# A change to a kernel

A Trainium2 kernel in raw Bass. Each change is traced through the code before it is run; then its result is given, and at the end why.

## The inputs

From the reference program:

~~~python
D_MODEL = 1024
BATCH = 1
SEQ = 512
DEPTH = 1
CHUNK = 64
EPS = 1e-6
ATTN_HEADS = 16
ATTN_KV_HEADS = 4
HEAD_DIM = 64
WINDOW = 128
WINDOW_CHUNKS = WINDOW // CHUNK
ROPE_THETA = 10000.0
Q_W = ATTN_HEADS * HEAD_DIM
KV_W = ATTN_KV_HEADS * HEAD_DIM
SSD_INNER = 2 * D_MODEL
SSD_HEAD_DIM = 64
SSD_HEADS = SSD_INNER // SSD_HEAD_DIM
SSD_GROUPS = 4
SSD_HPG = SSD_HEADS // SSD_GROUPS
SSD_STATE = 128
SSD_CONV = 4
BC_W = SSD_GROUPS * SSD_STATE
SSD_CONV_DIM = SSD_INNER + 2 * BC_W
D_FF = 2816
FFN_CONV = 3
IN_WIDTHS = (Q_W, KV_W, KV_W, SSD_INNER, SSD_CONV_DIM, SSD_HEADS, D_MODEL, D_MODEL)
D_IN = sum(IN_WIDTHS)
kernel_name = "hybrid_swa_sink_ssd_convffn_block"
_drawn_inputs = setup_inputs
def setup_inputs(seed: int = 0) -> dict:
    key = jax.random.key(seed)
    ks = jax.random.split(key, 24)
    nrm = lambda k, shape, scale: jax.random.normal(k, shape, jnp.float32) * scale
    gain = lambda k, n: 1.0 + nrm(k, (DEPTH, n), 0.05)
    dt0 = jnp.exp(jax.random.uniform(ks[6], (DEPTH, SSD_HEADS), jnp.float32,
                                     math.log(1e-3), math.log(1e-1)))
    offsets = jax.random.randint(ks[1], (BATCH, 1), 0, 4096, dtype=jnp.int32)
    return {
        "x": nrm(ks[0], (BATCH, SEQ, D_MODEL), 1.0),
        "positions": offsets + jnp.arange(SEQ, dtype=jnp.int32)[None, :],
        "mix_pre_norm": gain(ks[2], D_MODEL),
        "w_in": nrm(ks[3], (DEPTH, D_MODEL, D_IN), D_MODEL ** -0.5),
        "attn_sinks": nrm(ks[4], (DEPTH, ATTN_HEADS), 0.5),
        "ssd_conv_w": nrm(ks[5], (DEPTH, SSD_CONV, SSD_CONV_DIM), SSD_CONV ** -0.5),
        "ssd_conv_b": nrm(ks[7], (DEPTH, SSD_CONV_DIM), 0.02),
        "ssd_dt_bias": dt0 + jnp.log(-jnp.expm1(-dt0)),
        "ssd_a_log": jnp.log(jax.random.uniform(ks[8], (DEPTH, SSD_HEADS), jnp.float32, 1.0, 16.0)),
        "ssd_d": 1.0 + nrm(ks[9], (DEPTH, SSD_HEADS), 0.05),
        "ssd_norm": gain(ks[10], SSD_INNER),
        "w_attn_out": nrm(ks[11], (DEPTH, Q_W, D_MODEL), Q_W ** -0.5),
        "w_ssd_out": nrm(ks[12], (DEPTH, SSD_INNER, D_MODEL), SSD_INNER ** -0.5),
        "w_out": nrm(ks[13], (DEPTH, D_MODEL, D_MODEL), D_MODEL ** -0.5),
        "mix_post_norm": gain(ks[14], D_MODEL),
        "ffn_pre_norm": gain(ks[15], D_MODEL),
        "w_up": nrm(ks[16], (DEPTH, D_MODEL, 2 * D_FF), D_MODEL ** -0.5),
        "ffn_conv_w": nrm(ks[17], (DEPTH, FFN_CONV, 2 * D_FF), FFN_CONV ** -0.5),
        "ffn_conv_b": nrm(ks[18], (DEPTH, 2 * D_FF), 0.02),
        "w_down": nrm(ks[19], (DEPTH, D_FF, D_MODEL), D_FF ** -0.5),
        "ffn_post_norm": gain(ks[20], D_MODEL),
    }
def setup_inputs(seed=0):
    import zlib
    import numpy as np
    out = dict(_drawn_inputs(seed))
    spreads = {}
    factors = {'attn_sinks': 8.0, 'ffn_conv_b': 3.464}
    for name, (base, spread) in spreads.items():
        noise = np.random.default_rng([zlib.crc32(name.encode()), seed]).standard_normal(out[name].shape)
        drawn = base * np.exp(spread * noise) if base else spread * noise
        out[name] = __import__('jax').numpy.asarray(drawn.astype(out[name].dtype))
    for name, factor in factors.items():
        out[name] = (out[name] * factor).astype(out[name].dtype)
    return out
~~~

## The kernel

This version passes the check below. Parts that the changes do not touch are left out, as marked.

~~~python
from contextlib import ExitStack
import concourse.bass as bass
from concourse import mybir
F32 = mybir.dt.float32
F32R = mybir.dt.float32r
I32 = mybir.dt.int32
ALU = mybir.AluOpType
ACT = mybir.ActivationFunctionType
AX_X = mybir.AxisListType.X
P = 128
EPS = 1e-6
ROPE_THETA = 10000.0
# ... lines 13 to 16 left out
def hybrid_block(nc, x, positions, mix_pre_norm, w_in, attn_sinks, ssd_conv_w, ssd_conv_b, ssd_dt_bias,
                 ssd_a_log, ssd_d, ssd_norm, w_attn_out, w_ssd_out, w_out, mix_post_norm,
                 ffn_pre_norm, w_up, ffn_conv_w, ffn_conv_b, w_down, ffn_post_norm, out):
    S, D = x.shape[1], x.shape[2]
    NT, KD = S // P, D // P
    NG = 4
    HD, QH = 64, 4
    SH = 8
    QW, KW = QH * HD, HD
    XW = SH * HD
    BLK = 2048
    QKV = QW + 2 * KW
    NH = NG * SH
    QKV0 = QKV + NH
    HALF = HD // 2
    INNER, STATE_W = NG * XW, NG * P
# ... lines 33 to 41 left out
    FF = w_down.shape[1]
    KF = FF // P
    XT = (INNER + 2 * STATE_W) // P
    KI = INNER // P
# ... lines 46 to 48 left out
    PER_G = 7
    NR1 = KI + KD + 2 * KF + FTAPS * 2 * KF - P
    N_C1 = PER_G * NG
# ... lines 52 to 59 left out
    with ctx:
        def sb(name, shape, dt=F32, where=ctx):
            return where.enter_context(nc.sbuf_tensor(name, shape, dt))
        def sem(name):
            return ctx.enter_context(nc.semaphore(name))
# ... lines 65 to 69 left out
        oT = sb("oT", [P, KD, S])
        yT = sb("yT", [P, KI, S])
        ident = sb("ident", [P, P])
        par = sb("par", [P, 2, P])
# ... lines 74 to 78 left out
        gctx = ExitStack()
# ... lines 80 to 84 left out
        tri = sb("tri", [P, P], where=gctx)
        above_f = sb("above_f", [P, P], where=gctx)
        qkv_sb = sb("qkv_sb", [P, NT, QKV0], where=gctx)
        qk_rot = sb("qk_rot", [P, NT, QW + 2 * KW], where=gctx)
        rtmp = sb("rtmp", [P, QW + KW], where=gctx)
        va = sb("va", [P, NT + 1, HD], where=gctx)
# ... lines 91 to 94 left out
        conv = sb("conv", [P, 6, S], where=gctx)
        tanh_c = sb("tanh_c", [P, 2, S], where=gctx)
        x_tok = sb("x_tok", [P, NT, XW], where=gctx)
        decay_m = sb("decay_m", [P, SH, P], where=gctx)
        c_dec = sb("c_dec", [P, SH, P], where=gctx)
        sums_bc = sb("sums_bc", [P, SH, P], where=gctx)
        grow_bc = sb("grow_bc", [P, SH, P], where=gctx)
        probs = sb("probs", [P, QH, P], where=gctx)
# ... lines 103 to 109 stand in the diff
        dec = sb("dec", [P, 3, NT, NH], where=gctx)
# ... lines 111 to 116 stand in the diff
        prow = early[:, 0:3 * P].rearrange("p (a b) -> p a b", a=3)
        nrow = early[0:KD, 3 * P:4 * P]
        posi = early[0:NT, 4 * P:5 * P].bitcast(I32)
        inv = early[:, 5 * P:5 * P + HALF]
        gctx.close()
# ... lines 122 to 124 left out
        rhi = sb("rhi", [P, KF, S], F32R)
        rlo = sb("rlo", [P, KF, S], F32R)
        gt = sb("gt", [P, 2, S])
# ... lines 128 to 133 left out
        normw = oT[:, 0:4, :].rearrange("p a b -> p (a b)").rearrange("p (w d) -> p w d", w=2)
        ps = ctx.enter_context(nc.psum_tensor("ps", [P, 8, 512], F32))
        S_ = {}
        for name in (
            "x_in0", "x_in1", "x_in2", "x_in3", "consts_in", "par_in", "par2_in", "posT_ok", "pool_c", "loaded0", "loaded1", "hi_done", "lo_done", "blk_done",
            "band_zero", "dve_chain", "pool_chain", "xsq", "rstd", "xn", "xT_mm", "u_plain", "uhi_ok", "u_ok", "u2_ok", "parT_mm", "par_ok",
            "ang_ok", "rope_tab", "hp_ok",
# ... lines 141 to 147 stand in the diff
            "up_mm", "ftap", "fconv", "ftanh", "f_ok", "fhi_ok", "flo_ok", "fpar_ok", "dn_mm", "e_sq", "e_rstd", "e_ok", "stored",
        ):
# ... lines 150 to 154 left out
        def bank(b, n=512):
            return ps[:, b, 0:n]
        def plain(t):
            return two(work[:, 2 * t:2 * t + 2, :]).rearrange("p (k c) -> p k c", k=KD)
        def tile_done(eng, G, f):
            if f % 2 == 0:
                eng.wait_ge(s["conv_mm"], G * 3 + (f // 2 + 1))
# ... lines 162 to 167 stand in the diff
        def conv_col(G, f):
            return G + INNER // P if f == 0 else G + (INNER + STATE_W) // P if f == 1 else G * 4 + f - 2
        def group_heads(G):
            return slice(G * SH, (G + 1) * SH)
        def qkv_width(G):
            return QKV if G else QKV0
        def loaded_by(i, q, per=PER_G):
            return 64 * (i * per + q // 2 + 1)
        @block.sync
        def _(sp):
            def put(n, pieces):
                if n >= 2:
                    sp.wait_ge(s["lo_done"], n - 1)
# ... lines 181 to 189 left out
            def late_parameters():
# ... lines 191 to 195 left out
                at = 0
# ... lines 197 to 293 left out
        def _(pool):
            chain = [0]
            def link(ins):
                chain[0] += 1
                ins.then_inc(s["pool_chain"], 1)
                pool.wait_ge(s["pool_chain"], chain[0])
# ... lines 300 to 317 left out
            count = [HALF + 3]
# ... lines 319 to 347 left out
            pool.tensor_scalar(w0[:, NA:2 * NA], w1[:, NA:2 * NA], -1.0, 1.5707963267948966, ALU.mult, ALU.add).then_inc(s["ang_ok"], 1)
            def root_y(G):
# ... lines 350 to 352 left out
                pool.tensor_tensor(small[:, 20:24], small[:, 20:24], small[:, 0:1].to_broadcast([P, NT]), ALU.pow).then_inc(s["root_ok"], 1)
            def group(G):
                if G:
                    root_y(G - 1)
                view = lambda b: b[:, :].rearrange("p (h d) -> p h d", h=SH)
                for t in range(NT - 1):
                    T = G * NT + t
                    pool.wait_ge(s["decay_ok"], 1)
                    pool.wait_ge(s["st_mm"], G * (NT - 1) + t)
                    pool.wait_ge(s["xdt_ok"], T + 1)
                    pool.tensor_tensor(view(xdtd), view(xdt), dec[:, 0, t, group_heads(G)].unsqueeze(2).to_broadcast([P, SH, HD]),
# ... lines 364 to 370 stand in the diff
            for G in range(NG):
                group(G)
            root_y(NG - 1)
            for k in range(KD - 2):
                pool.wait_ge(s["mg_hi"], k + 1)
                pool.tensor_tensor(ulo[:, k, :], oT[:, k, :], uhi[:, k, :].bitcast(F32), ALU.subtract).then_inc(s["mg_lo"], 1)
# ... lines 377 to 393 left out
        def _(act):
            def hi(sl, landed, n_next, width=BLK, into=None):
                act.wait_ge(loaded[sl], landed)
                if n_next is not None:
                    act.wait_ge(s["blk_done"], n_next)
                act.activation(whi[sl][:, 0:width] if into is None else into, raw[sl][:, 0:width], ACT.Copy).then_inc(s["hi_done"], 1)
# ... lines 400 to 422 left out
            act.activation(fcw[:, :, :].rearrange("p k t -> p (k t)")[:, 0:P], ps[:, 3, NR1:NR1 + P], ACT.Copy).then_inc(s["par_ok"], 1)
# ... lines 424 to 430 left out
            for h in range(2):
                rows = slice(h * HD, (h + 1) * HD)
                act.activation(skip[rows, :], hp[rows, 2, :].rearrange("p (f a) -> p f a", a=2)[:, :, h], ACT.Copy).then_inc(s["hp_ok"], 1)
            def mean_y(G):
                act.wait_ge(s["norm_mm"], G + 1)
                act.wait_ge(s["root_ok"], G)
                act.activation(small[:, 16:20], ps[:, 7, 0:NT], ACT.Copy, scale=1.0 / XW).then_inc(s["mean_ok"], 1)
            def square_y(G):
# ... lines 439 to 444 stand in the diff
                    hi(q % 2, 64 * (q // 2 + 1), G * PER_G + j, width)
                def tap(f):
                    tile_done(act, G, f)
                    at = conv_col(G, f)
                    act.activation(conv[:, f, :], bank(4 + f % 4), ACT.Identity, scale=cw[:, TAPS - 1, at:at + 1],
                                   bias=cw[:, TAPS, at:at + 1]).then_inc(s["tapped"], 1)
                def tanh(f):
                    act.wait_ge(s["conv_ok"], G * 6 + (f + 1))
                    act.activation(tanh_c[:, f % 2, :], conv[:, f, :], ACT.Tanh).then_inc(s["tanhed"], 1)
                def tok(f):
                    act.wait_ge(s["tok_mm"], G * 5 + (f + 1))
                    if f == 0:
                        act.activation(b_tok[:, :], bank(TOK_BANK[0]), ACT.Copy).then_inc(s["tok_sb"], 1)
                    else:
                        act.activation(x_tok[:, :, (f - 1) * P:f * P], bank(TOK_BANK[f]).rearrange("p (t c) -> p t c", t=NT),
                                       ACT.Copy).then_inc(s["tok_sb"], 1)
                def gains(t, half):
                    T = G * NT + t
# ... lines 463 to 466 left out
                    for h in range(4 * half, 4 * half + 4):
                        at = G * SH + h
# ... lines 469 to 475 left out
                def skip_x(f):
                    act.wait_ge(s["hp_ok"], 3)
                    act.wait_ge(s["tok_mm"], G * 5 + f + 2)
                    act.activation(conv[:, 2 + f, :], conv[:, 2 + f, :], ACT.Copy,
                                   scale=skip[:, G * 4 + f:G * 4 + f + 1]).then_inc(s["skip_ok"], 1)
# ... lines 481 to 548 left out
                for t in range(NT):
                    T = G * NT + t
                    def softmax_exp():
                        act.wait_ge(s["smx"], T + 1)
                        act.wait_ge(s["pT_mm"], T)
# ... lines 554 to 557 left out
                    def tanh_gate(f):
                        if f % 2 == 0:
                            act.wait_ge(s["z_mm"], G * 2 + f // 2 + 1)
                        else:
                            act.wait_ge(s["blk_done"], G * PER_G + 6 + f // 2)
                        if f < 2:
                            act.wait_ge(s["silu_ok"], G * 6 + 5 + f)
                        else:
# ... lines 566 to 574 stand in the diff
                        for f in range(1, 4):
                            skip_x(f)
                    if t == 2:
# ... lines 578 to 583 stand in the diff
                    act.activation(pT[:, :, :].rearrange("p h l -> p (h l)"), bank(4), ACT.Copy).then_inc(s["pT_sb"], 1)
                    if t < NT - 1:
# ... lines 586 to 608 stand in the diff
                    else:
# ... lines 610 to 625 stand in the diff
                    n = i * 6 + (N_C2 + q)
                    hi((q + 1) % 2, 64 * (i * 3 + ((N_C2 + q + 1) // 2 + 1)), n)
                    if j == 0:
                        for m in range(2):
                            if m == 0:
                                act.wait_ge(s["gb_mm"], i * 2 + (r + 1))
                            else:
                                act.wait_ge(s["blk_done"], n + 1)
                            act.wait_ge(s["so_ok"], i * 4 + 2 * r)
                            act.activation(tga[m], bank(4 + m), ACT.Tanh, scale=0.5).then_inc(s["gb_tanh"], 1)
            act.wait_ge(s["blk_done"], N_D - 2)
            for k in range(KD):
                act.wait_ge(s["so_ok"], k + 1)
                act.activation(uhi[:, k, :], oT[:, k, :], ACT.Copy).then_inc(s["mg_hi"], 1)
# ... lines 640 to 659 left out
            def h_norm(t):
                act.wait_ge(s["h_rstd"], t + 1)
                act.activation(two(work[:, 2 * t:2 * t + 2, :]), resid[:, t, :], ACT.Copy,
                               scale=small[:, 36 + t:37 + t]).then_inc(s["hn_ok"], 1)
# ... lines 664 to 723 left out
        def _(dve):
            links = {"n": 0, "base": 0}
            def link(ins):
                links["n"] += 1
                ins.then_inc(s["dve_chain"], 1)
                dve.wait_ge(s["dve_chain"], links["base"] + links["n"])
            def lo(sl, done, width=BLK, h=None, into=None):
                dve.wait_ge(s["hi_done"], done)
                h = whi[sl][:, 0:width] if h is None else h
                dve.tensor_tensor(wlo[sl][:, 0:width] if into is None else into, raw[sl][:, 0:width], h.bitcast(F32),
                                  ALU.subtract).then_inc(s["lo_done"], 1)
            def heads(a, n, w):
                return a.unsqueeze(2).to_broadcast([P, n, w])
# ... lines 737 to 808 left out
            def gate_y(G):
                dve.wait_ge(s["zg_ok"], G * 4 + 4)
                dve.wait_ge(s["y_done"], G * NT + NT)
                for f in range(4):
                    y = yT[:, G * 4 + f, :]
                    dve.tensor_tensor(y, y, zg[:, f, :], ALU.mult).then_inc(s["gated"], 1)
            def sum_squares(G):
                dve.wait_ge(s["squared"], G * 4 + 4)
                for a, b in ((2, 3), (4, 5), (2, 4)):
                    ins = dve.tensor_tensor(conv[:, a, :], conv[:, a, :], conv[:, b, :], ALU.add)
                    if b != 4:
                        link(ins)
                    else:
                        ins.then_inc(s["sq_ok"], 1)
# ... lines 823 to 828 left out
                    dve.tensor_tensor(y, y, roots, ALU.mult).then_inc(s["yn_ok"], 1)
            def group(G):
                Q0 = PER_G * G
                sinkg = sinks[:, G * QH:(G + 1) * QH].rearrange("p (b a) -> p a b", a=2)
                def lo_next(j, width=BLK):
                    lo((Q0 + j + 1) % 2, G * PER_G + (j + 2), width)
                def taps(f):
                    dve.wait_ge(s["tapped"], G * 6 + (f + 1))
                    at = conv_col(G, f)
# ... lines 838 to 882 left out
                lo_next(4)
                taps(4)
                silu(3)
# ... lines 886 to 891 stand in the diff
                    c = slice(t * P, (t + 1) * P)
                    def gate(f):
                        dve.wait_ge(s["ztanh"], G * 4 + f + 1)
# ... lines 895 to 905 stand in the diff
                        sc = ps[:, 4:6, 0:2 * P].rearrange("p a (b k) -> p a b k", b=2)
                        mx = sm[:, 1, :].rearrange("p (a b) -> p a b", a=2)
                        if t == 0:
                            link(dve.memset(sc[0:64, :, :, 64:P], MASKED))
                        link(dve.tensor_reduce(sm[:, 0, :].rearrange("p (a b) -> p a b", a=2), sc, AX_X, ALU.max))
                        link(dve.tensor_tensor(mx, sm[:, 0, :].rearrange("p (a b) -> p a b", a=2), sinkg, ALU.max))
                        link(dve.tensor_scalar(sm[:, 2, :], sm[:, 1, :], -1.0, None, ALU.mult))
                        dve.tensor_tensor(sm[:, 3, :].rearrange("p (a b) -> p a b", a=2), sinkg, mx, ALU.subtract).then_inc(s["smx"], 1)
                    def divide():
                        dve.wait_ge(s["sexp"], (T + 1) * (QH + 1))
                        link(dve.tensor_tensor(sm[:, 2, :], sm[:, 0, :], sm[:, 3, :], ALU.add))
                        link(dve.reciprocal(sm[:, 3, :], sm[:, 2, :]))
                        dve.tensor_tensor(probs[:, :, :], probs[:, :, :], heads(sm[:, 3, :], QH, P), ALU.mult).then_inc(s["p_ok"], 1)
                    def times_dt():
                        dve.wait_ge(s["y_mm"], T)
# ... lines 921 to 995 stand in the diff
                for q in range(6):
                    r, j = divmod(q, 3)
                    n = i * 6 + (N_C2 + q)
                    lo((q + 1) % 2, n + 2)
                    if j == 2:
                        for m in range(2):
# ... lines 1002 to 1004 left out
                            else:
                                dve.wait_ge(s["blk_done"], n + 1)
# ... lines 1007 to 1009 left out
                            dve.tensor_tensor(o_, o_, gt[:, m:m + 1, :], ALU.add).then_inc(s["so_ok"], 1)
# ... lines 1011 to 1083 left out
            for t in range(NT - 1):
# ... lines 1085 to 1088 left out
                dve.scalar_tensor_tensor(out=wt, in0=wt, scalar=small[:, 48 + t:49 + t], in1=resid[:, t, :],
                                         op0=ALU.mult, op1=ALU.add).then_inc(s["e_ok"], 1)
            t = NT - 1
            for h in range(2):
                dve.wait_ge(s["e_sq"], NT + h)
                link(dve.tensor_tensor(work[:, 2 * t + h, :], bank(2 * t + h), normw[:, 1, 512 * h:512 * h + 512], ALU.mult))
            dve.wait_ge(s["e_rstd"], NT)
            for h in range(2):
                dve.scalar_tensor_tensor(out=work[:, 2 * t + h, :], in0=work[:, 2 * t + h, :], scalar=small[:, 48 + t:49 + t],
                                         in1=resid[:, t, 512 * h:512 * h + 512], op0=ALU.mult, op1=ALU.add).then_inc(s["e_ok"], 1)
        @block.tensor
# ... lines 1100 to 1113 stand in the diff
                pe.matmul(o, al, wh, start=False, stop=False)
                return pe.matmul(o, ah, wl, start=False, stop=last)
# ... lines 1116 to 1184 left out
            def products(G, t, weights, moving, first, last):
                for h in range(SH):
                    r = slice((h % 2) * HD, (h % 2 + 1) * HD)
                    ins = pe.matmul(ps[r, 2 + t % 2, (h // 2) * P:(h // 2 + 1) * P], weights[:, h * HD:(h + 1) * HD],
                                    moving[:, h, :], start=first if t == 0 else first and h < 2, stop=last if t == 0 else last and h >= SH - 2)
                return ins
            def diagonal(G, t):
                T = G * NT + t
                pe.wait_ge(s["m_ok"], T + 1)
                pe.wait_ge(s["xdt_ok"], T + 1)
                if t == 0:
                    pe.wait_ge(s["y_done"], max(T - 1, 0))
                    pe.wait_ge(s["tok_sb"], G * 5 + 1)
                products(G, t, xdt, decay_m, t == 0, True).then_inc(s["y_mm"], 1)
            def turn_p(G, t):
                pe.wait_ge(s["p_ok"], G * NT + t + 1)
                for h in range(QH):
                    ins = pe.transpose(ps[:, 4, h * P:(h + 1) * P], probs[:, h, :], ident[:, :])
                ins.then_inc(s["pT_mm"], 1)
            def weigh_values(G, t):
# ... lines 1205 to 1217 stand in the diff
                for t in range(NT):
                    ins = pe.matmul(ps[:, 7, t:t + 1], conv[:, 2, t * P:(t + 1) * P], ones[:, 0:1], start=True, stop=True)
                ins.then_inc(s["norm_mm"], 1)
            def group(G):
                Q0 = PER_G * G
                def block_ready(j):
                    pe.wait_ge(s["lo_done"], G * PER_G + (j + 1))
                    return (Q0 + j) % 2
                def before_tile(t):
# ... lines 1227 to 1230 left out
                    elif t == 2:
                        pe.wait_ge(s["y_done"], G * NT - 1)
                    else:
                        pe.wait_ge(s["y_done"], G * NT)
                for h in range(2):
# ... lines 1236 to 1238 left out
                    sl = block_ready(h)
                    wh, wl = (w[sl][:, 0:4 * qkv_width(G)].rearrange("p (k n) -> p k n", k=4) for w in (whi, wlo))
                    for t in range(NT):
# ... lines 1242 to 1245 left out
                        for k in range(4):
                            ins = tokens(bank(t, qkv_width(G)), uhi[:, 4 * h + k, c], ulo[:, 4 * h + k, c], wh[:, k, :], wl[:, k, :],
                                         h == 0 and k == 0, h == 1 and k == 3)
                        if t == NT - 1:
                            ins.then_inc(s["blk_done"], 1)
# ... lines 1251 to 1256 stand in the diff
                        elif h == 0 and t == 2:
                            weigh_values(G - 1, NT - 1)
                if G:
                    norm_sums(G - 1)
                def conv_tiles(j):
                    sl = block_ready(j)
# ... lines 1263 to 1273 stand in the diff
                            pe.wait_ge(s["conv_ok"], G * 6 + (f - 3))
                        features(4 + f % 4, sl, m, u).then_inc(s["conv_mm"] if m == 0 else s["blk_done"], 1)
                conv_tiles(2)
                pe.wait_ge(s["qkv_sb"], G * NT + NT)
# ... lines 1278 to 1289 left out
                def tok(f):
                    pe.wait_ge(s["silu_ok"], G * 6 + (1 if f == 0 else f + 2))
# ... lines 1292 to 1295 left out
                    elif f == 2:
                        pe.wait_ge(s["decay_ok"], 1)
# ... lines 1298 to 1304 stand in the diff
                def z_tile(f):
                    if f == 0:
                        pe.wait_ge(s["qkT_sb"], G * 3 + 1)
                    elif f == 1:
                        pe.wait_ge(s["tok_sb"], G * 5 + 2)
                    else:
                        pe.wait_ge(s["zg_ok"], G * 4 + f - 1)
                    sl = block_ready(5 + f // 2)
# ... lines 1313 to 1333 stand in the diff
                    for h in range(QH):
                        b, o = 4 + h % 2, (h // 2) * P
                        ins = pe.matmul(ps[:, b, o:o + P], qB[:, h, c], kB[:, c], start=True, stop=True)
                    ins.then_inc(s["s_mm"], 1)
                    if t == 0:
                        for f in range(2, 5):
# ... lines 1340 to 1362 stand in the diff
            def gate_a(i, first=False):
                n = i * 2 + N_C1
                if first:
                    pe.wait_ge(s["zg_ok"], NG * 4)
                pe.wait_ge(s["lo_done"], n + 1)
# ... lines 1368 to 1386 stand in the diff
            gate_a(0, True)
            with pe.Fori(1, NG) as i:
# ... lines 1389 to 1395 stand in the diff
                    r, j = divmod(q, 3)
                    pe.wait_ge(s["lo_done"], i * 6 + (N_C2 + q + 1))
                    if j == 0:
                        pe.wait_ge(s["gb_tanh"], i * 4 + 2 * r)
                        features(4, q % 2, 0, u).then_inc(s["gb_mm"], 1)
                        features(5, q % 2, 1, u).then_inc(s["blk_done"], 1)
                    elif j == 1:
                        pe.wait_ge(s["so_ok"], i * 4 + 2 * r)
                        y = lambda k: (rhi[:, k, :], rlo[:, k, :])
                        features(6, q % 2, 0, y, True, False)
# ... lines 1406 to 1412 stand in the diff
                def part(b, k, t, halves=range(2)):
                    wh, wl = tiles(whi[b % 2][:, :], 2), tiles(wlo[b % 2][:, :], 2)
                    c = slice(t * P, (t + 1) * P)
# ... lines 1416 to 1422 left out
                def ready(b):
                    pe.wait_ge(s["lo_done"], n0 + b + 1)
# ... lines 1425 to 1463 left out
            half = slice(0, S // 2), slice(S // 2, S)
# ... lines 1465 to 1511 left out
~~~

## The check

Each version is built for the chip and then run in the instruction-level simulator with its race detector on. The run must end, and the outputs must be finite and agree with the reference within bounds. A version can fail by a data race, a semaphore race, a deadlock, NaN or inf, wrong values, a read of memory that it has not written, or a refusal by the build. The simulator fills memory that was never written with NaN and refuses most reads of bytes that still belong to an earlier tile. The race detector takes semaphore waits and drains, with what follows from them, as order. Queue order serves between TensorE's matmuls and transposes, except in the row-tile case below; on another engine it does not order a compute instruction's write after an earlier compute instruction's read, whatever the distance. It also counts as data races, when nothing orders them, two engines on one PSUM bank and 32-partition quadrant, reads included; two matmuls from different row tiles of one tiling mode into one bank and quadrant; and two Pool instructions in which different Q7 cores both read or both write the same 16 partitions, the cores being counted from each operand's start partition. A wait on an engine's compute instruction covers its earlier compute instructions. Most reads of SBUF or PSUM bytes last written under another tensor's name are refused, padding included.

## Change 1, to the kernel above

~~~diff
--- before.py
+++ after.py
@@ -103,7 +103,6 @@
         pT = sb("pT", [P, QH, P], where=gctx)
         zg = sb("zg", [P, 4, S], where=gctx)
         ones = sb("ones", [P, P], where=gctx)
-        cb_m = sb("cb_m", [P, P], where=gctx)
         sum_s = sb("sum_s", [P, NT, NH], where=gctx)
         adt = sb("adt", [P, NT * NH], where=gctx)
         dt_s = sb("dt_s", [P, NT, NH], where=gctx)
@@ -111,6 +110,7 @@
         state = sb("state", [P, XW], where=gctx)
         xdtd = sb("xdtd", [P, XW], where=gctx)
         sm = sb("sm", [P, 4, QH], where=gctx)
+        cb_m = qkv_sb[:, :, 0:P]
         dtw = decay_m[:, 0:6, :]
         sum_rows = decay_m[:, 6:8, :]
         early = zg[:, 0:2, :].rearrange("p a b -> p (a b)")
@@ -141,7 +141,7 @@
             "qkv_mm", "qkv_sb", "roped", "va_ok", "dtabs", "dtexp", "dt_ok", "decay_mm", "decay_ok",
             "qkT_mm", "qkT_sb", "conv_mm", "tapped", "conv_ok", "tanhed", "silu_ok", "tok_mm", "tok_sb",
             "rows_ok", "rows_out", "sums_in", "grow_in", "fell", "lexp", "grown", "skip_ok", "cb_mm", "cbm_ok", "s_mm", "smx", "sexp", "p_ok", "z_mm", "ztanh", "zg_ok",
-            "m_ok", "pT_mm", "pT_sb", "y_mm", "y_done", "xdt_ok", "xdtd_ok", "st_mm", "st_ok", "gated", "squared", "sq_ok",
+            "m_ok", "pT_mm", "pT_sb", "off_mm", "scaled", "y_mm", "y_done", "xdt_ok", "xdtd_ok", "st_mm", "st_ok", "gated", "squared", "sq_ok",
             "norm_mm", "mean_ok", "root_ok", "roots_out", "roots_in", "yn_ok", "o_mm", "o_sb",
             "split_hi", "split_lo", "ga_mm", "ga_tanh", "at_mm", "at_ok", "gb_mm", "gb_tanh", "so_mm", "so_ok",
             "mg_hi", "mg_lo", "mg_lo2", "res_in", "out_mm", "d_sq", "d_rstd", "d_h", "h_sq", "h_rstd", "hn_ok", "hT_mm", "h_plain", "h_hi", "h_ok",
@@ -162,6 +162,8 @@
             else:
                 eng.wait_ge(s["blk_done"], G * PER_G + (3 + f // 2))
         TOK_BANK = (2, 1, 3, 7, 6)
+        O_ORDER = (1, 2, 3, 4, 5, 0, 6, 7)
+        Y_TILE = tuple(range(KD)) + tuple(range(2 * KD, KF)) + tuple(range(KD, 2 * KD + KI - KF))
         cw = par[:, 0, 0:NCP].rearrange("p (k t) -> p k t", k=TAPS + 1)
         root_scr = nc.dram_tensor("roots_scratch", (NG, P, NT), F32).ap()
         sum_scr = nc.dram_tensor("sum_rows_scratch", (2, P, P), F32).ap()
@@ -364,7 +366,11 @@
                                        ALU.mult).then_inc(s["xdtd_ok"], 1)
                     pool.wait_ge(s["grow_in"], 16 * (G * (NT - 1) + t + 1))
                     pool.wait_ge(s["silu_ok"], G * 6 + 2)
-                    pool.wait_ge(s["y_mm"], T + 1 if t else T)
+                    if t:
+                        pool.wait_ge(s["scaled"], G * (NT - 2) + t)
+                    else:
+                        pool.wait_ge(s["y_mm"], T)
+                        pool.wait_ge(s["lo_done"], G * PER_G + 7)
                     pool.tensor_tensor(c_dec[:, :, :], grow_bc[:, :, :],
                                        conv[:, 1, (t + 1) * P:(t + 2) * P].unsqueeze(1).to_broadcast([P, SH, P]),
                                        ALU.mult).then_inc(s["grown"], 1)
@@ -439,6 +445,8 @@
                 for f in range(4):
                     act.wait_ge(s["gated"], G * 4 + f + 1)
                     act.activation(conv[:, 2 + f, :], yT[:, G * 4 + f, :], ACT.Square).then_inc(s["squared"], 1)
+            def split_o(k):
+                act.activation(rhi[:, KD + k, :], oT[:, k, :], ACT.Copy).then_inc(s["split_hi"], 1)
             def group(G):
                 def hi_next(j, width=BLK):
                     q = PER_G * G + j + 1
@@ -566,9 +574,9 @@
                             act.wait_ge(s["zg_ok"], G * 4 + f - 1)
                         act.activation(tanh_c[:, f % 2, :], bank(f % 2), ACT.Tanh, scale=0.5).then_inc(s["ztanh"], 1)
                     if t == 0:
+                        tanh_gate(0)
                         for f in range(2, 5):
                             tok(f)
-                        tanh_gate(0)
                     softmax_exp()
                     if t == 0:
                         hi_next(5)
@@ -578,6 +586,9 @@
                         hi_next(6, 4 * QKV if G < NG - 1 else BLK)
                     if t == NT - 1:
                         hi_next(7, 4 * QKV if G < NG - 1 else BLK)
+                        if G == NG - 1:
+                            for k in O_ORDER[0:5]:
+                                split_o(k)
                     else:
                         tanh_gate(t + 1)
                     act.wait_ge(s["pT_mm"], T + 1)
@@ -586,23 +597,19 @@
                         gains(t + 1, 0)
                     act.wait_ge(s["o_mm"], T + 1)
                     act.activation(oT[:, bass.ds(G * 2, 2), t * P:(t + 1) * P],
-                                   bank(4, 2 * P).rearrange("p (f c) -> p f c", f=2), ACT.Copy, scale=0.5).then_inc(s["o_sb"], 1)
+                                   bank(6, 2 * P).rearrange("p (f c) -> p f c", f=2), ACT.Copy, scale=0.5).then_inc(s["o_sb"], 1)
                     if t < NT - 1:
                         gains(t + 1, 1)
             for G in range(NG):
                 group(G)
             act.wait_ge(s["o_sb"], NG * NT)
-            for k in range(KD):
-                act.activation(rhi[:, KD + k, :], oT[:, k, :], ACT.Copy).then_inc(s["split_hi"], 1)
+            for k in O_ORDER[5:]:
+                split_o(k)
             SN = 0
-            act.wait_ge(s["yn_ok"], KD)
-            for k in range(KD):
-                act.activation(rhi[:, k, :], yT[:, k, :], ACT.Copy, scale=par[:, 1, SN + k:SN + k + 1]).then_inc(s["split_hi"], 1)
-            square_y(NG - 1)
-            def gate_a(i, first=False):
+            def split_y(k):
+                act.activation(rhi[:, Y_TILE[k], :], yT[:, k, :], ACT.Copy, scale=par[:, 1, SN + k:SN + k + 1]).then_inc(s["split_hi"], 1)
+            def gates_a(i):
                 n = i * 2 + N_C1
-                if not first:
-                    hi(1, 64 * (i + (N_C1 // 2 + 1)), n)
                 for m in range(2):
                     if m == 0:
                         act.wait_ge(s["ga_mm"], i + 1)
@@ -610,16 +617,29 @@
                         act.wait_ge(s["blk_done"], n + 1)
                     act.wait_ge(s["at_ok"], i * 2)
                     act.activation(tga[m], bank(m), ACT.Tanh, scale=0.5).then_inc(s["ga_tanh"], 1)
-                hi(0, 64 * (i + (N_C1 // 2 + 2)), n + 1)
-            gate_a(0, True)
+            def hi_gate(i):
+                hi(0, 64 * (i + (N_C1 // 2 + 2)), i * 2 + N_C1 + 1)
+            def hi_attention(i):
+                hi(1, 64 * (i + (N_C1 // 2 + 1)), i * 2 + N_C1)
+            hi_gate(0)
+            square_y(NG - 1)
+            gates_a(0)
+            act.wait_ge(s["yn_ok"], KD)
+            for k in range(KD):
+                split_y(k)
             mean_y(NG - 1)
-            with act.Fori(1, NG) as i:
-                gate_a(i)
+            for i in range(1, NG):
+                hi_attention(i)
+                gates_a(i)
+                hi_gate(i)
+                if i == 2:
+                    act.wait_ge(s["yn_ok"], KI)
+                    for k in range(KD, KF - KD):
+                        split_y(k)
             act.wait_ge(s["at_ok"], 2 * NG)
             act.wait_ge(s["blk_done"], N_C2)
-            act.wait_ge(s["yn_ok"], KI)
-            for k in range(KD, KI):
-                act.activation(rhi[:, k, :], yT[:, k, :], ACT.Copy, scale=par[:, 1, SN + k:SN + k + 1]).then_inc(s["split_hi"], 1)
+            for k in range(KF - KD, KI):
+                split_y(k)
             with act.Fori(0, NG // 2) as i:
                 for q in range(6):
                     r, j = divmod(q, 3)
@@ -886,6 +906,9 @@
                 taps(5)
                 silu(4)
                 silu(5)
+                dve.wait_ge(s["cb_mm"], G + 1)
+                dve.tensor_tensor(cb_m, bank(6).rearrange("p (t l) -> p t l", t=NT), tri[:, :].unsqueeze(1).to_broadcast([P, NT, P]),
+                                  ALU.mult).then_inc(s["cbm_ok"], 1)
                 h8 = lambda b: b.rearrange("p (h d) -> p h d", h=SH)
                 for t in range(NT):
                     T = G * NT + t
@@ -895,11 +918,10 @@
                         dve.scalar_tensor_tensor(out=zg[:, f, :], in0=tanh_c[:, f % 2, :], scalar=1.0, in1=bank(f % 2),
                                                  op0=ALU.add, op1=ALU.mult).then_inc(s["zg_ok"], 1)
                     def masked_gains():
-                        dve.wait_ge(s["cbm_ok"], T + 1)
                         for q in range(2):
                             dve.wait_ge(s["lexp"], 2 * T + q + 1)
                             m = decay_m[:, 4 * q:4 * q + 4, :]
-                            ins = dve.tensor_tensor(m, m, cb_m[:, :].unsqueeze(1).to_broadcast([P, 4, P]), ALU.mult)
+                            ins = dve.tensor_tensor(m, m, cb_m[:, t:t + 1, :].to_broadcast([P, 4, P]), ALU.mult)
                         ins.then_inc(s["m_ok"], 1)
                     def maximum():
                         dve.wait_ge(s["s_mm"], T + 1)
@@ -921,75 +943,78 @@
                         if t == 0:
                             dve.wait_ge(s["tok_sb"], G * 5 + 5)
                         dve.tensor_tensor(h8(xdt[:, :]), h8(x_tok[:, t, :]), heads(dt_s[:, t, group_heads(G)], SH, HD), ALU.mult).then_inc(s["xdt_ok"], 1)
-                    def masked_cb():
-                        dve.wait_ge(s["cb_mm"], T + 1)
-                        dve.tensor_tensor(cb_m[:, :], bank(6, P), tri[:, :], ALU.mult).then_inc(s["cbm_ok"], 1)
-                    masked_cb()
+                    maximum()
                     if t == 0:
-                        masked_gains()
-                        maximum()
-                        times_dt()
+                        dve.wait_ge(s["cbm_ok"], G + 1)
+                    masked_gains()
+                    times_dt()
+                    divide()
+                    if t == 0:
                         gate(0)
-                        divide()
                         lo_next(5)
-                    else:
-                        maximum()
-                        masked_gains()
-                        times_dt()
-                        divide()
+                    if t == 2:
+                        lo_next(6, 4 * QKV if G < NG - 1 else BLK)
                     if t < NT - 1:
                         gate(t + 1)
-                    if t == 2:
-                        lo_next(6, 4 * QKV if G < NG - 1 else BLK)
-                    if t == NT - 1:
+                    else:
                         lo_next(7, 4 * QKV if G < NG - 1 else BLK)
+                    if 0 < t < NT - 1:
+                        dve.wait_ge(s["off_mm"], G * (NT - 1) + t)
+                        dve.tensor_tensor(h8(state[:, :]), h8(state[:, :]), heads(dec[:, 2, t, group_heads(G)], SH, HD),
+                                          ALU.mult).then_inc(s["scaled"], 1)
+                        dve.wait_ge(s["scaled"], G * (NT - 2) + t)
+                        dve.wait_ge(s["st_mm"], G * (NT - 1) + (t + 1))
+                        dve.tensor_tensor(state[:, :], state[:, :], bank(7), ALU.add).then_inc(s["st_ok"], 1)
                     dve.wait_ge(s["y_mm"], T + 1)
                     dve.wait_ge(s["skip_ok"], G * 4 + 4)
                     dve.tensor_tensor(yT[:, G * 4:G * 4 + 4, c], bank(2 + t % 2).rearrange("p (f c) -> p f c", f=4), conv[:, 2:6, c],
                                       ALU.add).then_inc(s["y_done"], 1)
-                    if t < NT - 1:
-                        dve.wait_ge(s["st_mm"], G * (NT - 1) + (t + 1))
-                        if t == 0:
-                            dve.tensor_copy(state[:, :], bank(7)).then_inc(s["st_ok"], 1)
-                        else:
-                            link(dve.tensor_tensor(h8(state[:, :]), h8(state[:, :]), heads(dec[:, 2, t, group_heads(G)], SH, HD), ALU.mult))
-                            dve.tensor_tensor(state[:, :], state[:, :], bank(7), ALU.add).then_inc(s["st_ok"], 1)
+                    if t == 0:
+                        dve.wait_ge(s["st_mm"], G * (NT - 1) + 1)
+                        dve.tensor_copy(state[:, :], bank(7)).then_inc(s["st_ok"], 1)
                 if G < NG - 1:
                     gate_y(G)
             for G in range(NG):
                 group(G)
-            for k in range(KD):
-                dve.wait_ge(s["split_hi"], k + 1)
+            def split_o(at):
+                k = O_ORDER[at]
+                dve.wait_ge(s["split_hi"], at + 1)
                 dve.tensor_tensor(rlo[:, KD + k, :], oT[:, k, :], rhi[:, KD + k, :].bitcast(F32), ALU.subtract).then_inc(s["split_lo"], 1)
-            def split_y(k, count):
-                dve.wait_ge(s["split_hi"], count)
-                dve.scalar_tensor_tensor(out=rlo[:, k, :], in0=yT[:, k, :], scalar=par[:, 1, k:k + 1],
-                                         in1=rhi[:, k, :].bitcast(F32), op0=ALU.mult, op1=ALU.subtract).then_inc(s["split_lo"], 1)
-            gate_y(NG - 1)
-            for k in range(KD // 2):
-                split_y(k, KD + k + 1)
-            sum_squares(NG - 1)
-            def gate_a(i, first=False):
+            def split_y(k):
+                dve.wait_ge(s["split_hi"], KD + k + 1)
+                dve.scalar_tensor_tensor(out=rlo[:, Y_TILE[k], :], in0=yT[:, k, :], scalar=par[:, 1, k:k + 1],
+                                         in1=rhi[:, Y_TILE[k], :].bitcast(F32), op0=ALU.mult, op1=ALU.subtract).then_inc(s["split_lo"], 1)
+            def gate_a(i):
                 n = i * 2 + N_C1
-                if not first:
+                if i:
                     lo(1, n + 2)
-                lo(0, n + 3)
+                    lo(0, n + 3)
                 for m in range(2):
                     dve.wait_ge(s["ga_tanh"], i * 2 + (m + 1))
                     if m == 0:
                         dve.wait_ge(s["at_mm"], i + 1)
                     else:
                         dve.wait_ge(s["blk_done"], n + 2)
-                    dve.scalar_tensor_tensor(out=oT[:, bass.ds(i * 2 + m, 1), :], in0=gt[:, m:m + 1, :], scalar=1.0,
+                    dve.scalar_tensor_tensor(out=oT[:, i * 2 + m:i * 2 + m + 1, :], in0=gt[:, m:m + 1, :], scalar=1.0,
                                              in1=ps[:, 2 + m:3 + m, :], op0=ALU.add, op1=ALU.mult).then_inc(s["at_ok"], 1)
-            gate_a(0, True)
+            for at in range(5):
+                split_o(at)
+            gate_y(NG - 1)
+            for at in range(5, KD):
+                split_o(at)
+            lo(0, N_C1 + 3)
+            sum_squares(NG - 1)
+            gate_a(0)
+            for k in range(KD):
+                split_y(k)
+            gate_a(1)
             normalize(NG - 1)
-            for k in range(KD // 2, KD):
-                split_y(k, KD + k + 1)
-            with dve.Fori(1, NG) as i:
-                gate_a(i)
-            for k in range(KD, KI):
-                split_y(k, KD + k + 1)
+            gate_a(2)
+            for k in range(KD, KF - KD):
+                split_y(k)
+            gate_a(3)
+            for k in range(KF - KD, KI):
+                split_y(k)
             before = links["n"]
             with dve.Fori(0, NG // 2) as i:
                 links["n"], links["base"] = 0, i * 4 + before
@@ -1100,14 +1125,14 @@
         def _(pe):
             def tiles(w, k):
                 return w.rearrange("p (k n) -> p k n", k=k)
-            def features(b, sl, m, acts, first=True, last=True, span=slice(0, S), split=None):
+            def features(b, sl, m, acts, first=True, last=True, span=slice(0, S), split=None, ks=tuple(range(KD))):
                 hi_, lo_ = (tiles(w, KD) for w in split or (whi[sl][:, :], wlo[sl][:, :]))
-                for k in range(KD):
+                for k in ks:
                     ah, al = acts(k)
                     c = slice(m * P, (m + 1) * P)
-                    pe.matmul(bank(b)[:, span], hi_[:, k, c], ah[:, span], start=first and k == 0, stop=False)
+                    pe.matmul(bank(b)[:, span], hi_[:, k, c], ah[:, span], start=first and k == ks[0], stop=False)
                     pe.matmul(bank(b)[:, span], hi_[:, k, c], al[:, span], start=False, stop=False)
-                    ins = pe.matmul(bank(b)[:, span], lo_[:, k, c], ah[:, span], start=False, stop=last and k == KD - 1)
+                    ins = pe.matmul(bank(b)[:, span], lo_[:, k, c], ah[:, span], start=False, stop=last and k == ks[-1])
                 return ins
             def tokens(o, ah, al, wh, wl, first, last):
                 pe.matmul(o, ah, wh, start=first, stop=False)
@@ -1205,13 +1230,26 @@
                 T = G * NT + t
                 pe.wait_ge(s["pT_sb"], T + 1)
                 pe.wait_ge(s["va_ok"], T * 2 + 2)
-                for h in range(QH):
-                    r = slice((h % 2) * 64, (h % 2) * 64 + 64)
-                    for half in (1, 0):
-                        o = ps[r, 4, (h // 2) * P + 64 * half:(h // 2) * P + 64 * half + 64]
-                        v = qkv_sb[:, t, QW + KW:QW + 2 * KW] if half else va[:, t, :]
-                        ins = pe.matmul(o, v, pT[:, (h % 2) * 2 + h // 2, 64 * half:64 * half + 64], start=True, stop=True)
+                if t:
+                    pe.wait_ge(s["o_sb"], T)
+                else:
+                    pe.wait_ge(s["tok_sb"], G * 5 + 5)
+                for half in (1, 0):
+                    cols = slice(64 * half, 64 * half + 64)
+                    v = qkv_sb[:, t, QW + KW:QW + 2 * KW] if half else va[:, t, :]
+                    for a in range(2):
+                        o = ps[64 * a:64 * a + 64, 6, 0:2 * P].rearrange("p (f c) -> p f c", f=2)[:, :, cols]
+                        ins = pe.matmul(o, v, pT[:, 2 * a:2 * a + 2, cols], start=True, stop=True)
                 ins.then_inc(s["o_mm"], 1)
+            def from_state(G, t):
+                T = G * NT + t
+                pe.wait_ge(s["st_ok"], G * (NT - 1) + t)
+                pe.wait_ge(s["grown"], G * (NT - 1) + t)
+                if T > 1:
+                    pe.wait_ge(s["y_done"], T - 1)
+                if t == 1:
+                    pe.wait_ge(s["tok_sb"], G * 5 + 3)
+                products(G, t, state, c_dec, True, False).then_inc(s["off_mm"], 1)
             def norm_sums(G):
                 pe.wait_ge(s["sq_ok"], G + 1)
                 pe.wait_ge(s["st_ok"], (G + 1) * (NT - 1))
@@ -1251,6 +1289,7 @@
                         elif h == 1:
                             ins.then_inc(s["qkv_mm"], 1)
                         if h == 0 and t == 0:
+                            from_state(G - 1, NT - 1)
                             diagonal(G - 1, NT - 1)
                         elif h == 0 and t == 1:
                             turn_p(G - 1, NT - 1)
@@ -1263,11 +1302,11 @@
                     for m in range(2):
                         f = 2 * (j - 2) + m
                         if f == 0:
-                            pe.wait_ge(s["o_sb"], G * NT)
+                            pe.wait_ge(s["pT_sb"], G * NT)
                         elif f == 1:
                             pe.wait_ge(s["sexp"], G * NT * (QH + 1))
                         elif f == 2:
-                            pe.wait_ge(s["cbm_ok"], G * NT)
+                            pe.wait_ge(s["o_sb"], G * NT)
                         elif f == 3:
                             pe.wait_ge(s["mean_ok"], G)
                         else:
@@ -1298,7 +1337,7 @@
                     elif f == 3:
                         pe.wait_ge(s["conv_ok"], G * 6 + 4)
                     else:
-                        pe.wait_ge(s["cbm_ok"], G * NT + 1)
+                        pe.wait_ge(s["cbm_ok"], G + 1)
                     for t in range(NT):
                         ins = pe.transpose(ps[:, TOK_BANK[f], t * P:(t + 1) * P], conv[:, f + (f > 0), t * P:(t + 1) * P], ident[:, :])
                     ins.then_inc(s["tok_mm"], 1)
@@ -1313,21 +1352,19 @@
                     features(f % 2, sl, f % 2, u).then_inc(s["z_mm"] if f % 2 == 0 else s["blk_done"], 1)
                 tok(0)
                 tok(1)
+                pe.wait_ge(s["silu_ok"], G * 6 + 2)
+                pe.wait_ge(s["conv_ok"], G * 6 + 3)
+                for t in range(NT):
+                    c = slice(t * P, (t + 1) * P)
+                    ins = pe.matmul(ps[:, 6, c], conv[:, 0, c], conv[:, 1, c], start=True, stop=True)
+                ins.then_inc(s["cb_mm"], 1)
+                z_tile(0)
                 for t in range(NT):
                     T = G * NT + t
                     c = slice(t * P, (t + 1) * P)
-                    pe.wait_ge(s["silu_ok"], G * 6 + 2)
-                    if t == 0:
-                        pe.wait_ge(s["conv_ok"], G * 6 + 3)
-                    else:
-                        pe.wait_ge(s["cbm_ok"], T)
-                        pe.wait_ge(s["tok_sb"], G * 5 + 5)
-                    pe.matmul(bank(6, P), conv[:, 0, c], conv[:, 1, c], start=True, stop=True).then_inc(s["cb_mm"], 1)
-                    if t == 0:
-                        z_tile(0)
                     pe.wait_ge(s["qkT_sb"], G * 3 + 3)
                     if t:
-                        pe.wait_ge(s["o_sb"], T)
+                        pe.wait_ge(s["pT_sb"], T)
                         pe.wait_ge(s["sexp"], T * (QH + 1))
                     else:
                         pe.wait_ge(s["conv_ok"], G * 6 + 6)
@@ -1340,23 +1377,16 @@
                             tok(f)
                     if t < NT - 1:
                         z_tile(t + 1)
-                        turn_p(G, t)
-                    if t:
-                        pe.wait_ge(s["st_ok"], G * (NT - 1) + t)
-                        pe.wait_ge(s["grown"], G * (NT - 1) + t)
-                        if T > 1:
-                            pe.wait_ge(s["y_done"], T - 1)
-                        if t == 1:
-                            pe.wait_ge(s["tok_sb"], G * 5 + 3)
-                        products(G, t, state, c_dec, True, False)
-                    if t < NT - 1:
-                        diagonal(G, t)
                         pe.wait_ge(s["xdtd_ok"], G * (NT - 1) + t + 1)
                         if t:
                             pe.wait_ge(s["st_ok"], G * (NT - 1) + t)
                         else:
                             pe.wait_ge(s["tok_sb"], G * 5 + 5)
                         pe.matmul(bank(7), b_tok[:, c], xdtd[:, :], start=True, stop=True).then_inc(s["st_mm"], 1)
+                        turn_p(G, t)
+                        if t:
+                            from_state(G, t)
+                        diagonal(G, t)
                         weigh_values(G, t)
             for G in range(NG):
                 group(G)
@@ -1368,19 +1398,21 @@
                 pe.wait_ge(s["ga_tanh"], i * 2)
                 features(0, 0, 0, u).then_inc(s["ga_mm"], 1)
                 if first:
+                    from_state(NG - 1, NT - 1)
                     diagonal(NG - 1, NT - 1)
                     turn_p(NG - 1, NT - 1)
+                features(1, 0, 1, u).then_inc(s["blk_done"], 1)
+                if first:
                     weigh_values(NG - 1, NT - 1)
-                features(1, 0, 1, u).then_inc(s["blk_done"], 1)
                 pe.wait_ge(s["lo_done"], n + 2)
                 pe.wait_ge(s["at_ok"], i * 2)
                 if first:
                     pe.wait_ge(s["y_done"], NG * NT)
                 def o(k):
                     if first:
-                        pe.wait_ge(s["split_lo"], k + 1)
+                        pe.wait_ge(s["split_lo"], O_ORDER.index(k) + 1)
                     return rhi[:, KD + k, :], rlo[:, KD + k, :]
-                features(2, 1, 0, o).then_inc(s["at_mm"], 1)
+                features(2, 1, 0, o, ks=O_ORDER).then_inc(s["at_mm"], 1)
                 features(3, 1, 1, o).then_inc(s["blk_done"], 1)
                 if first:
                     norm_sums(NG - 1)
@@ -1389,7 +1421,6 @@
                 gate_a(i)
             pe.wait_ge(s["o_sb"], NG * NT)
             pe.wait_ge(s["sexp"], NG * NT * (QH + 1))
-            pe.wait_ge(s["cbm_ok"], NG * NT)
             pe.wait_ge(s["mean_ok"], NG)
             with pe.Fori(0, NG // 2) as i:
                 for q in range(6):
@@ -1406,7 +1437,7 @@
                         features(7, q % 2, 1, y, True, False).then_inc(s["blk_done"], 1)
                     else:
                         pe.wait_ge(s["split_lo"], KD + KI)
-                        y = lambda k: (rhi[:, KD + k, :], rlo[:, KD + k, :])
+                        y = lambda k: (rhi[:, Y_TILE[KD + k], :], rlo[:, Y_TILE[KD + k], :])
                         features(6, q % 2, 0, y, False, True).then_inc(s["so_mm"], 1)
                         features(7, q % 2, 1, y, False, True).then_inc(s["blk_done"], 1)
             def all_tokens(n, n0, acts_hi, acts_lo, tile_ok, bank_ok, done, between=lambda t, b: None):
~~~

### Trace

1. The diff, in order.
- `cb_m` becomes `qkv_sb[:, :, 0:P]`, one plane per t; its own buffer goes.
- Semaphores `off_mm`, `scaled` appear; `O_ORDER` and `Y_TILE` are index tables.
- Pool: the wait before `c_dec` becomes `scaled` (t>0), or `y_mm` and `lo_done` (t=0).
- ACT: gate 0 moves before the toks; five `split_o` run in G=3, t=3; `o_sb` copies bank 6; the tail is unrolled and reordered.
- DVE: one masked product per group; state is scaled before `st_mm`; the tail is reordered.
- PE: `features` takes `ks`; `weigh_values` moves to bank 6 with four matmuls; `from_state` is split out; one `cb_mm` per group; `st_mm` comes earlier; conv, tok and tail waits change.

2. `cb_m` content. DVE waits `cb_mm` G+1 and writes Q columns 0..127 of all four planes. Rope reads those columns; its lines are left out. The qk products need rope's results, and PE waits `qkT_sb` while loading heads; the transposes sit in left-out lines ahead of `tok`, so ahead of `cb_mm` on the queue. V is at columns 320..383, untouched. Later overwrite: group G+1's qkv copy needs its `qkv_mm`, given at h=1, after `diagonal(G, 3)` at h=0, t=0 waited `m_ok` 4G+4. That covers the last `masked_gains` read. DVE's own read follows `wait_ge(s["cbm_ok"], G + 1)`. Closed.

3. Bank 6 round. Conv f=2 uses bank 6, read by then at `conv_ok` 6G+3, which PE waits before the four products. Their columns are disjoint, each start=True, with no accumulation. `tok(4)` waits `cbm_ok` G+1. `weigh_values` at t=0 waits `tok_sb` 5G+5, later `o_sb` T. The next conv f=2 waits `o_sb` 4(G+1). Each overwrite follows the last reader. Conv f=0 on bank 4 waits `pT_sb`, conv f=1 on bank 5 waits `sexp`. The scores at t>0 wait both.

4. Does the new `weigh_values` keep the heads? Old h maps to partitions 64(h%2), block h//2, pT index 2(h%2)+h//2. New a=h%2 takes pT[2a], pT[2a+1] into f=0,1. Same values; output and moving operand are both [.,2,64]. Contraction is 128 rows, so only column tiles differ. The Trainium skill's PSUM page says start clears written bits, not data, so the half written first survives.

5. State recurrence. `off_mm` rises three times per group (t=1,2,3); after t in group G it is 3G+t. DVE waits 3G+1 and 3G+2. `scaled` rises twice: 2G+1, 2G+2, matching `G * (NT - 2) + t`. At t=1: PE gives st_mm 3G+2, then `from_state(1)`; DVE scales after off_mm 3G+1, self-waits `scaled`, waits st_mm 3G+2, adds bank 7, and st_ok becomes 3G+2. PE's st matmul at t=2 waits st_ok 3G+2. At t=0 the copy into `state` comes after `y_mm` 4G+1, whose queue position covers the previous group's `from_state(3)`. Closed.

6. `c_dec`. Pool t=0 waits y_mm 4G, covering the old group's last read. t=1 waits scaled 2G+1, which follows off_mm 3G+1, the read by `from_state(1)`; t=2 likewise. Could these deadlock? `from_state(2)` needs grown 3G+2, needing scaled 2G+1 from DVE t=1, needing off_mm 3G+1. The added `lo_done` 7G+7 comes from `lo_next(5)` at DVE t=0, before DVE waits `y_mm` 4G+1; it needs ACT `hi_next(5)`, ztanh and sexp, none of which need this group's `grown`. No cycle.

7. `xdt` and `xdtd` with the early st matmul. DVE t=1 writes `xdt` after y_mm 4G+1, and after st_mm 3G+1 at the end of t=0, so Pool's read is done. PE t=1 needs xdtd_ok 3G+2, from xdt_ok 4G+2 and st_mm 3G+1. At that point DVE needs s_mm, lexp and sexp only; PE already issued s_mm. Closed.

8. Start of a group. PE: tok 0, tok 1, cb, z_tile(0), scores, tok 2..4. ACT `tanh_gate(0)` waits z_mm 2G+1 and silu_ok 6G+5; both come before anything that waits tok 2..4. `z_tile(2)` needs zg_ok 4G+1 and lo_done 7G+7, both from DVE t=0; `z_tile(3)` needs zg_ok 4G+2, also t=0. No cycle.

9. Y banks. `from_state(G-1, 3)` now follows qkv tile 0 (bank 0) and writes bank 3, waiting y_done T-1. `diagonal` follows and adds with start false. Qkv tile 3 waits y_done 4G. Closed.

10. Does `rhi`, which reuses the group's space, hit live bytes in ACT's early `split_o`? Tiles 9..13 are bytes 18432..28671 of the reused span. Printed sizes before the left-out lines 91-94: tri and above_f 1024, qkv_sb 6656, qk_rot 6144, rtmp 1280, va 1280, making 16384 plus whatever lines 80-84 hold. `qB`+`kB` by use are 8192+2048 = 10240, exactly five tiles. Their last read, s_mm 16, is implied by `softmax_exp`'s `smx` wait; `b_tok`'s last read precedes it on PE. The order 1..5 first, 0,6,7 after `o_sb` 16, suits va and xdt still being live. The exact offsets are in left-out lines. The source, oT tiles 1..5, was written by ACT in groups 0..2; PE's conv f=2 waited `o_sb` 12 and ACT waited later conv results, so that read is ordered.

11. `rlo` tiles 9..13 are bytes 63488..73727. On the same sizes they lie in c_dec, sums_bc and grow_bc; DVE has waited y_mm 16. Tiles 8,14,15 follow split_hi 6..8, after o_mm 16. `gate_y` reads zg beyond these. rhi tiles 16..21, over conv, are written only after `yn_ok` 16. Could `roots`, read by `normalize`, lie under rlo 4..7, now written before it? Its buffer stands in left-out lines; no fault can be printed from that.

12. `Y_TILE`: 0..7, 16..21, 8, 9 is 16 entries. Tiles 8,9 held attention halves; ACT rewrites them after `blk_done` N_C2, DVE after split_hi 23, 24. PE's second half reads `Y_TILE[KD + k]` and waits split_lo 24; its first half is covered by lo_done from DVE's later loop.

13. Tail counts. N_C1=28. hi_done is 30, `hi_gate(0)` makes 31, matching `lo(0, N_C1 + 3)`; i=1 gives 32, 33, matching n+2, n+3. DVE's wait for 33 needs ACT `gates_a(1)`, needing ga_mm 2, lo_done 31 and at_ok 2, all earlier. `square_y` needs gated, before DVE's sum and `gate_a(0)`. Normalize follows `gate_a(1)`; its root comes from `mean_y` before i=1. ACT's `yn_ok` 16 wait at i=2 follows `hi_gate(2)`; DVE normalized before `gate_a(2)`. DVE's split_y 8..13 needs split_hi 17..22, given at i=2. No cycle.

14. Split order. PE waits `O_ORDER.index(k) + 1`, the index DVE counts; start falls on ks[0]=1. `split_hi` for y is KD+k+1 on both sides.

15. Weighing. No printed line fails. The riskiest access is the early `rhi` write over group buffers, closed for scores by `act.wait_ge(s["smx"], T + 1)`; what remains open is placement in left-out lines. The forecast is a pass.

Verdict before the run: it passes the check (chance of passing: 77 in 100).

### Result

The version passed the check. It also gave the right result on a Trainium2 chip.

## Why change 1 passed

A near version failed with a data race:

~~~text
RaceCondition: Single-core race (core 0)
WRITE(rhi) without proper synchronization with prior op READ(rhi) which is PE instruction #2244, but this WRITE is only synchronized with PE instructions through #2226.
Prior Instruction I-6071 :  PE Matmult out=[dt.float32@ps_set+1024:[[4096, 128], [1, 512]]] in=[dt.float32r@rhi_set+4096:[[11264, 128], [1, 512]], dt.float32r@wlo1_set:[[2048, 128], [1, 128]]] start_tensor_calc=False stop_tensor_calc=False tile_size=(128, 128) tile_position=(0, 0) 
[cut]
~~~

From that version to this one:

~~~diff
--- before.py
+++ after.py
@@ -164,4 +164,5 @@
         TOK_BANK = (2, 1, 3, 7, 6)
         O_ORDER = (1, 2, 3, 4, 5, 0, 6, 7)
+        Y_TILE = tuple(range(KD)) + tuple(range(2 * KD, KF)) + tuple(range(KD, 2 * KD + KI - KF))
         cw = par[:, 0, 0:NCP].rearrange("p (k t) -> p k t", k=TAPS + 1)
         root_scr = nc.dram_tensor("roots_scratch", (NG, P, NT), F32).ap()
@@ -607,5 +608,5 @@
             SN = 0
             def split_y(k):
-                act.activation(rhi[:, k, :], yT[:, k, :], ACT.Copy, scale=par[:, 1, SN + k:SN + k + 1]).then_inc(s["split_hi"], 1)
+                act.activation(rhi[:, Y_TILE[k], :], yT[:, k, :], ACT.Copy, scale=par[:, 1, SN + k:SN + k + 1]).then_inc(s["split_hi"], 1)
             def gates_a(i):
                 n = i * 2 + N_C1
@@ -634,8 +635,10 @@
                 if i == 2:
                     act.wait_ge(s["yn_ok"], KI)
-                    for k in range(KD, KI):
+                    for k in range(KD, KF - KD):
                         split_y(k)
             act.wait_ge(s["at_ok"], 2 * NG)
             act.wait_ge(s["blk_done"], N_C2)
+            for k in range(KF - KD, KI):
+                split_y(k)
             with act.Fori(0, NG // 2) as i:
                 for q in range(6):
@@ -980,6 +983,6 @@
             def split_y(k):
                 dve.wait_ge(s["split_hi"], KD + k + 1)
-                dve.scalar_tensor_tensor(out=rlo[:, k, :], in0=yT[:, k, :], scalar=par[:, 1, k:k + 1],
-                                         in1=rhi[:, k, :].bitcast(F32), op0=ALU.mult, op1=ALU.subtract).then_inc(s["split_lo"], 1)
+                dve.scalar_tensor_tensor(out=rlo[:, Y_TILE[k], :], in0=yT[:, k, :], scalar=par[:, 1, k:k + 1],
+                                         in1=rhi[:, Y_TILE[k], :].bitcast(F32), op0=ALU.mult, op1=ALU.subtract).then_inc(s["split_lo"], 1)
             def gate_a(i):
                 n = i * 2 + N_C1
@@ -1008,7 +1011,9 @@
             normalize(NG - 1)
             gate_a(2)
-            for k in range(KD, KI):
+            for k in range(KD, KF - KD):
                 split_y(k)
             gate_a(3)
+            for k in range(KF - KD, KI):
+                split_y(k)
             before = links["n"]
             with dve.Fori(0, NG // 2) as i:
@@ -1433,5 +1438,5 @@
                     else:
                         pe.wait_ge(s["split_lo"], KD + KI)
-                        y = lambda k: (rhi[:, KD + k, :], rlo[:, KD + k, :])
+                        y = lambda k: (rhi[:, Y_TILE[KD + k], :], rlo[:, Y_TILE[KD + k], :])
                         features(6, q % 2, 0, y, False, True).then_inc(s["so_mm"], 1)
                         features(7, q % 2, 1, y, False, True).then_inc(s["blk_done"], 1)
~~~

The place closest to breaking is the early gated-y split on ACT. `rhi` tiles 8 to 15 hold the attention operand that PE reads through `return rhi[:, KD + k, :], rlo[:, KD + k, :]` in every `gate_a(i)`, up to i = 3.

The near version wrote `rhi[:, k, :]` for k = 8 to 15 at `if i == 2:`. ACT was then ordered only behind PE's gate products of i = 2, through `blk_done`. The message names `ps_set+1024`, bank 2, `rhi_set+4096`, tile 8, and `wlo1`: the k = 0 low product of `features(2, 1, 0, o, ks=O_ORDER)`. With k = 0 sixth in `O_ORDER` and three matmuls per tile it is the 18th, and 2226 + 18 = 2244, so i = 2 is likely.

Now `Y_TILE` sends k = 8 to 13 to tiles 16 to 21, which no attention product reads. k = 14 and 15 go to tiles 8 and 9, and ACT writes them only after `act.wait_ge(s["blk_done"], N_C2)`. DVE writes the matching `rlo` tiles behind `split_hi` 23 and 24. PE reads by the same table. The deciding rule comes from the message and the stated check: a write needs a semaphore path from another engine's earlier read.

The trace in hindsight. The forecast was right. Step 12 decided it, with the table and the `blk_done` wait.

Step 11's placement, "they lie in c_dec, sums_bc and grow_bc", cannot be settled from the printed sizes, since the left-out lines 80 to 84 and 91 to 94 also hold buffers of the group, and the declarations of `b_tok` and `xdt` are not printed. The pass does not contradict it: DVE writes `rlo` tiles 9 to 13 without waiting for PE's last reads of `pT`, so they cannot lie over `pT`.

Step 7 is false: DVE "needs s_mm, lexp and sexp only". `times_dt` also waits `y_mm` 4G+1, and `divide`, which waits sexp for t = 1, comes after it. PE issues that diagonal earlier, so no cycle follows.

Steps 10 and 11 rested on left-out lines. The run settles their placement doubts, roots included, for the checker.

To carry over. When a split or copy into a reused operand tile is moved earlier, list the last matmul that reads each destination tile and find the wait that covers it; give tiles without one a free slot, and make writer and reader index through the same table.
